# A change to a kernel

A Trainium2 kernel in Tile for eight cores. Each change is traced through the code before it is run; then its result is given, and at the end why.

## The inputs

From the reference program:

~~~python
D_MODEL = 1024
BATCH = 1
SEQ = 256
DEPTH = 2
CHUNK = 64
Q_BLOCK = 128
HEAD_DIM = 64
A_HEADS = 8
A_KV_HEADS = 2
A_WINDOW = 128
A_WINDOW_CHUNKS = A_WINDOW // CHUNK
B_HEADS = 8
FORGET_BIAS_INIT = 2.0
C_HEADS = D_MODEL // (2 * HEAD_DIM)
A_Q = A_HEADS * HEAD_DIM
A_KV = A_KV_HEADS * HEAD_DIM
B_W = B_HEADS * HEAD_DIM
EVEN_IN = A_Q + 2 * A_KV + 3 * B_W + B_HEADS
EVEN_MIX = A_Q + B_W
C_QK = 2 * C_HEADS * HEAD_DIM
C_V = C_HEADS * 2 * HEAD_DIM
ODD_IN = 2 * C_QK + C_V
D_FF = 2816
N_EXPERTS = 8
TOP_K = 2
D_FF_EXPERT = 3584
MOE_BLOCK = 256
N_EVEN = (DEPTH + 1) // 2
N_ODD = DEPTH // 2
ALPHA = (2.0 * DEPTH) ** 0.25
BETA = (8.0 * DEPTH) ** -0.25
LN_EPS = 1e-5
RMS_EPS = 1e-5
NEG_INF = -1e30
kernel_name = "hybrid_swa_fox_diffattn_moe_deepnorm"
_drawn_inputs = setup_float32
def setup_float32(seed: int = 0) -> dict:
    key = jax.random.key(0)
    ks = iter(jax.random.split(key, 32))
    def nrm(shape, scale):
        return scale * jax.random.normal(next(ks), shape, jnp.float32)
    D = D_MODEL
    return {
        "x": nrm((BATCH, SEQ, D), 1.0),
        "e_w_in": nrm((N_EVEN, D, EVEN_IN), D ** -0.5),
        "e_b_forget": FORGET_BIAS_INIT + nrm((N_EVEN, B_HEADS), 0.1),
        "e_sinks": nrm((N_EVEN, A_HEADS), 0.5),
        "e_w_out": nrm((N_EVEN, EVEN_MIX, D), BETA * EVEN_MIX ** -0.5),
        "e_ln1_g": 1.0 + nrm((N_EVEN, D), 0.02),
        "e_ln1_b": nrm((N_EVEN, D), 0.02),
        "e_w_gate": nrm((N_EVEN, D, D_FF), D ** -0.5),
        "e_w_up": nrm((N_EVEN, D, D_FF), D ** -0.5),
        "e_w_down": nrm((N_EVEN, D_FF, D), BETA * D_FF ** -0.5),
        "e_ln2_g": 1.0 + nrm((N_EVEN, D), 0.02),
        "e_ln2_b": nrm((N_EVEN, D), 0.02),
        "o_w_in": nrm((N_ODD, D, ODD_IN), D ** -0.5),
        "o_lambda_q1": nrm((N_ODD, HEAD_DIM), 0.1),
        "o_lambda_k1": nrm((N_ODD, HEAD_DIM), 0.1),
        "o_lambda_q2": nrm((N_ODD, HEAD_DIM), 0.1),
        "o_lambda_k2": nrm((N_ODD, HEAD_DIM), 0.1),
        "o_subln_g": 1.0 + nrm((N_ODD, 2 * HEAD_DIM), 0.02),
        "o_w_out": nrm((N_ODD, C_V, D), BETA * C_V ** -0.5),
        "o_ln1_g": 1.0 + nrm((N_ODD, D), 0.02),
        "o_ln1_b": nrm((N_ODD, D), 0.02),
        "o_w_router": nrm((N_ODD, D, N_EXPERTS), D ** -0.5),
        "o_w_gate": nrm((N_ODD, N_EXPERTS, D, D_FF_EXPERT), D ** -0.5),
        "o_w_up": nrm((N_ODD, N_EXPERTS, D, D_FF_EXPERT), D ** -0.5),
        "o_w_down": nrm((N_ODD, N_EXPERTS, D_FF_EXPERT, D), BETA * D_FF_EXPERT ** -0.5),
        "o_ln2_g": 1.0 + nrm((N_ODD, D), 0.02),
        "o_ln2_b": nrm((N_ODD, D), 0.02),
    }
def setup_float32(seed=0):
    import zlib
    import numpy as np
    out = dict(_drawn_inputs(seed))
    spreads = {}
    factors = {'e_b_forget': 64.0,
     'e_sinks': 8.0,
     'o_lambda_q1': 3.264,
     'o_lambda_k1': 5.007,
     'o_lambda_q2': 3.233,
     'o_lambda_k2': 4.407,
     'o_subln_g': 7.521,
     'o_ln2_g': 7.793,
     'o_ln2_b': 7.844}
    for name, (base, spread) in spreads.items():
        noise = np.random.default_rng([zlib.crc32(name.encode()), seed]).standard_normal(out[name].shape)
        drawn = base * np.exp(spread * noise) if base else spread * noise
        out[name] = __import__('jax').numpy.asarray(drawn.astype(out[name].dtype))
    for name, factor in factors.items():
        out[name] = (out[name] * factor).astype(out[name].dtype)
    return out
def setup_inputs():
    return {k: jnp.asarray(v).astype(jnp.bfloat16) for k, v in setup_float32(0).items()}
~~~

## The kernel

This version passes the check below. Parts that the changes do not touch are left out, as marked.

~~~python
import math
import ml_dtypes
import numpy as np
import concourse.bass as bass
from concourse import mybir
F32 = mybir.dt.float32
BF = mybir.dt.bfloat16
ACT = mybir.ActivationFunctionType
ALU = mybir.AluOpType
AX = mybir.AxisListType
RG = [list(range(8))]
# ... lines 12 to 17 stand in the diff
    return {
        "e_w_gate": (None, None, c),
        "e_w_up": (None, None, c),
        "e_w_down": (None, c, None),
        "o_w_gate": (None, None, None, c),
        "o_w_up": (None, None, None, c),
        "o_w_down": (None, None, c, None),
    }
def _tables():
    i = np.arange(128)[:, None]
    t = {}
    q = np.concatenate([np.zeros(128), np.ones(256)]).astype(int)
    k = np.concatenate([np.arange(128), np.arange(256)])
    qq = q[None, :] * 128 + i
    kk = k[None, :]
    dist = np.abs(qq - kk).astype(np.float32)
    cq, ck = qq // 64, kk // 64
    t["da"] = np.where((ck == cq) | (ck == cq - 1), -dist, NEG)
    t["dc"] = np.where(ck <= cq, -dist, NEG)
    t["mb"] = np.where(kk <= qq, 0.0, NEG)
    t["u0"] = (i <= kk).astype(np.float32)
    u1 = ((i + 128) <= kk).astype(np.float32)
    t["u1"] = u1[:, 256:384]
    t["id"] = np.eye(128, dtype=np.float32)
    sel = np.zeros((128, 2, 32), np.float32)
    for p in range(128):
# ... lines 44 to 89 stand in the diff
        wkk = st([128, 8, 128], BF, "wk")
# ... lines 91 to 158 stand in the diff
                cc.wait_inc(cc.sems[0], inc, acquire=[dst])
        def mm(o, l, r, start, stop, **kw):
            return nc.tensor.matmul(o, lhsT=l, rhs=r, start=start, stop=stop, **kw)
        def softmax_rows(S, extra=None):
            m = wk.tile([128, 2], F32, name="m")
            nc.vector.reduce_max(out=m[:, 0:1], in_=S[:, 0:128], axis=AX.X)
            nc.vector.reduce_max(out=m[:, 1:2], in_=S[:, 128:384], axis=AX.X)
            nb = wk.tile([128, 2], F32, name="nb")
            if extra is not None:
                nc.vector.tensor_scalar(out=nb[:], in0=m[:], scalar1=extra, scalar2=-0.125, op0=ALU.max, op1=ALU.mult)
            else:
                nc.vector.tensor_scalar(out=nb[:], in0=m[:], scalar1=-0.125, scalar2=None, op0=ALU.mult)
            l = wk.tile([128, 2], F32, name="l")
            P = wk.tile([128, 384], BF, name="P")
            nc.scalar.activation(P[:, 0:128], S[:, 0:128], ACT.Exp, bias=nb[:, 0:1], scale=0.125, accum_out=l[:, 0:1])
            nc.scalar.activation(P[:, 128:384], S[:, 128:384], ACT.Exp, bias=nb[:, 1:2], scale=0.125, accum_out=l[:, 1:2])
            return P, l, nb
        def transpose3(Pn):
            T = ps(BF)
            nc.tensor.transpose(T[:, 0:128], Pn[:, 0:128], ident)
            nc.tensor.transpose(T[:, 128:256], Pn[:, 128:256], ident)
            nc.tensor.transpose(T[:, 256:384], Pn[:, 256:384], ident)
# ... lines 181 to 191 stand in the diff
            mv = st([128, 2], F32, name + "m")
            nc.vector.tensor_copy(mv[:], pst[:, 0:2])
            m2 = st([128, 1], F32, name + "m2")
            nc.vector.scalar_tensor_tensor(out=m2[:], in0=mv[:, 0:1], scalar=mv[:, 0:1], in1=mv[:, 1:2], op0=ALU.mult, op1=ALU.subtract)
            nc.vector.tensor_scalar(out=m2[:], in0=m2[:], scalar1=-1.0, scalar2=EPS, op0=ALU.mult, op1=ALU.add)
            lnv = st([128, 1], F32, name + "lv")
# ... lines 198 to 211 stand in the diff
            T = ps(BF)
            nc.tensor.transpose(T[:, 0:128], y16[:, 0:128], ident)
            nc.tensor.transpose(T[:, 128:256], y16[:, 128:256], ident)
# ... lines 215 to 221 stand in the diff
            return g[:, :, k, :].rearrange("p r (b t) -> p b r t", b=2)
        def outproj(ot, w, name):
            og = st([128, 8, 32], BF, name + "og")
            exchange(og[:], ot[:], rearrange="R p (S x) -> S p R x")
            z = ps()
            for r in range(8):
                for q in range(4):
                    mm(z[q * 32:q * 32 + 32, 0:256], og[:, r, :], w[:, r, q * 256:(q + 1) * 256], r == 0, r == 7,
# ... lines 230 to 236 stand in the diff
                for q in range(4):
# ... lines 238 to 244 stand in the diff
        skf = st([128, 1], F32, "skf")
# ... lines 246 to 252 stand in the diff
                nc.tensor.transpose(T[:, k * 128:(k + 1) * 128], xs[:, b, k * 128:(k + 1) * 128], ident)
            Tv = T[:].rearrange("p (k t) -> p k t", k=8)
            nc.vector.tensor_copy(xT[:, 0:4, b * 128:(b + 1) * 128], Tv[:, 0:4])
# ... lines 256 to 262 stand in the diff
            for k in range(8):
                mm(pq[:, 0:256], wq_[:, k, :], mov(k), k == 0, k == 7)
            nc.vector.tensor_copy(qz_[0:64, 0], pq[0:64, 0:256])
            nc.scalar.copy(qz_[64:128, 1], pq[64:128, 0:256])
            pk = ps()
            for k in range(8):
                mm(pk[:, 0:256], wk_[:, k, :], mov(k), k == 0, k == 7)
            kk = st([128, 256], BF, name + "kk")
            nc.vector.tensor_copy(kk[:], pk[:, 0:256])
            v = st([128, 2, 128], BF, name + "v")
            pvs = []
            if stat is None:
                pv = ps()
                for k in range(8):
                    mm(pv[:, 0:256], wv_[:, k, :], mov(k), k == 0, k == 7)
                vt = st([128, 256], BF, name + "vt")
                nc.scalar.copy(vt[:], pv[:, 0:256])
                TV = ps(BF)
                for b in range(2):
                    nc.tensor.transpose(TV[:, b * 128:(b + 1) * 128], vt[:, b * 128:(b + 1) * 128], ident)
# ... lines 283 to 317 left out
        for c0, c1, kn in ((0, 128, 128), (128, 384, 256)):
# ... lines 319 to 325 left out
            mm(SB[:, c0:c1], lbc(llo, 0), tab("u0", c0, c1), False, True)
        ot = st([128, 256], BF, "ot")
        otv = ot[:].rearrange("p (s b t) -> p b s t", s=8, b=2)
        for hd, S in ((0, SA), (1, SB)):
            P, l, nb = softmax_rows(S, sk8[:, 0:1] if hd == 0 else None)
            if hd == 0:
                es = wk.tile([128, 2], F32, name="es")
                nc.scalar.activation(es[:], nb[:], ACT.Exp, bias=skf[:, 0:1])
                nc.vector.tensor_add(l[:], l[:], es[:])
            r = wk.tile([128, 2], F32, name="r")
            nc.vector.reciprocal(r[:], l[:])
            Pn = wk.tile([128, 384], BF, name="Pn")
            nc.vector.tensor_scalar(out=Pn[:, 0:128], in0=P[:, 0:128], scalar1=r[:, 0:1], scalar2=None, op0=ALU.mult)
            nc.vector.tensor_scalar(out=Pn[:, 128:384], in0=P[:, 128:384], scalar1=r[:, 1:2], scalar2=None, op0=ALU.mult)
            PT = transpose3(Pn)
            O = ps()
            mm(O[:, 0:128], v[:, 0], PT[:, 0:128], True, True)
            mm(O[:, 128:256], v[:, 0], PT[:, 128:256], True, False)
            mm(O[:, 128:256], v[:, 1], PT[:, 256:384], False, True)
            a, b = hd * 64, hd * 64 + 64
            nc.scalar.copy(otv[a:b], O[a:b, 0:256].rearrange("p (b s t) -> p b s t", b=2, s=8))
        z = outproj(ot, wo, "p0")
        x1f, x1b = layernorm(z[:, 0:256], xr[:], *ln["e_ln1"], "l1")
# ... lines 349 to 361 stand in the diff
            pgu = ps()
            for k in range(8):
                mm(pgu[0:n, 0:256], fg[:, k, m * 128:m * 128 + n], movT(x1T, k), k == 0, k == 7)
# ... lines 365 to 371 stand in the diff
                for m in range(3):
                    n = 128 if m < 2 else 96
                    mm(py[:], hT[0:n, m, b * 128:(b + 1) * 128], fd[0:n, m, h * 512:(h + 1) * 512], m == 0, m == 2)
                if h == 0:
                    nc.vector.tensor_copy(yp[:, b, h * 512:(h + 1) * 512], py[:])
# ... lines 377 to 382 stand in the diff
        nc.vector.tensor_mul(lp[:, 0], lamv[:, 0], lamv[:, 1])
        nc.vector.tensor_mul(lp[:, 1], lamv[:, 2], lamv[:, 3])
        ls = st([128, 2], F32, "ls")
        nc.vector.reduce_sum(out=ls[:], in_=lp[:], axis=AX.X)
        le = st([128, 2], F32, "le")
        nc.scalar.activation(le[:], ls[:], ACT.Exp)
        nlam = st([128, 1], F32, "nlam")
        nc.vector.tensor_sub(nlam[:], le[:, 1:2], le[:, 0:1])
        nc.vector.tensor_scalar(out=nlam[:], in0=nlam[:], scalar1=-LAM_INIT, scalar2=None, op0=ALU.add)
        sgf = st([128, 1], F32, "sgf")
        nc.vector.tensor_scalar(out=sgf[:], in0=sg[:], scalar1=1.0 - LAM_INIT, scalar2=None, op0=ALU.mult)
        kk, v, _ = qkv(lambda k: movT(x2T, k),
                       None,
                       wq1, wk1, wv1, 128, qz1, "c")
        Ps = []
        for i in range(2):
            S = ps()
            for c0, c1, kn in ((0, 128, 128), (128, 384, 256)):
                q0 = 0 if c0 == 0 else 128
                mm(S[:, c0:c1], sident[:], tab("dc", c0, c1), True, False)
                mm(S[:, c0:c1], qz1[:, i, q0:q0 + 128], kk[:, 0:kn], False, True)
            P, l, nb = softmax_rows(S)
            r = wk.tile([128, 2], F32, name="r")
# ... lines 406 to 412 left out
        for sl, j in ((slice(0, 128), 0), (slice(128, 384), 1)):
            nc.vector.tensor_scalar(out=Pa[:, sl], in0=P1[:, sl], scalar1=r1[:, j:j + 1], scalar2=None, op0=ALU.mult)
            nc.vector.scalar_tensor_tensor(out=Pn[:, sl], in0=P2[:, sl], scalar=r2[:, j:j + 1], in1=Pa[:, sl], op0=ALU.mult, op1=ALU.add)
        PT = transpose3(Pn)
        O = ps()
        mm(O[:, 0:128], PT[:, 0:128], v[:, 0], True, True)
        mm(O[:, 128:256], PT[:, 128:256], v[:, 0], True, False, skip_group_check=True)
        mm(O[:, 128:256], PT[:, 256:384], v[:, 1], False, True, skip_group_check=True)
        ss = st([128, 2], F32, "ss")
        oj = st([128, 256], F32, "oj")
        for b in range(2):
            nc.scalar.activation(oj[:, b * 128:(b + 1) * 128], O[:, b * 128:(b + 1) * 128], ACT.Square, accum_out=ss[:, b:b + 1])
        nc.vector.tensor_scalar(out=ss[:], in0=ss[:], scalar1=1.0 / 128.0, scalar2=EPS, op0=ALU.mult, op1=ALU.add)
        sl_ = st([128, 2], F32, "sl")
        nc.scalar.activation(sl_[:], ss[:], ACT.Ln)
        sr_ = st([128, 2], F32, "sr")
        nc.scalar.activation(sr_[:], sl_[:], ACT.Exp, scale=-0.5)
        on = st([128, 2, 128], BF, "on")
        for b in range(2):
            nc.vector.tensor_scalar(out=on[:, b], in0=O[:, b * 128:(b + 1) * 128], scalar1=sr_[:, b:b + 1], scalar2=None, op0=ALU.mult)
        T = ps(BF)
        for b in range(2):
            nc.tensor.transpose(T[:, b * 128:(b + 1) * 128], on[:, b], ident)
        ot1 = st([128, 256], BF, "ot1")
# ... lines 437 to 444 stand in the diff
        x3Tf = st([128, 2, 128], F32, "x3Tf")
        nc.vector.tensor_copy(x3Tf[:], TF[:, 0:256].rearrange("p (h c) -> p h c", h=2))
        wrf = st([128, 8, 8], F32, "wrf")
        nc.vector.tensor_copy(wrf[:], wr[:])
        pl = ps()
# ... lines 450 to 526 stand in the diff
                p0 = q * 32 + b * 16
                eng = nc.sync if (q * 2 + b) % 2 else nc.scalar
                eng.dma_start(out=out[0, b * 128:(b + 1) * 128, q * 256:(q + 1) * 256].rearrange("(r t) f -> t r f", r=8),
                              in_=og[p0:p0 + 16])
~~~

## The check

Each version is built for the chip and then run in the instruction-level simulator with its race detector on. The run must end, and the outputs must be finite and agree with the reference within bounds. A version can fail by a data race, a semaphore race, a deadlock, NaN or inf, wrong values, a read of memory that it has not written, or a refusal by the build. The simulator fills memory that was never written with NaN and refuses most reads of bytes that still belong to an earlier tile. Tile gives a tile its slot at its first write; tiles of one tag take their slots in the order in which the code first writes them, while other ready work may be reordered; a deadlock over slots is found when the kernel is built. The race detector takes semaphore waits and drains, with what follows from them, as order. Queue order serves between TensorE's matmuls and transposes, except in the row-tile case below; on another engine it does not order a compute instruction's write after an earlier compute instruction's read, whatever the distance. It also counts as data races, when nothing orders them, two engines on one PSUM bank and 32-partition quadrant, reads included; two matmuls from different row tiles of one tiling mode into one bank and quadrant; and two Pool instructions in which different Q7 cores both read or both write the same 16 partitions, the cores being counted from each operand's start partition. A wait on an engine's compute instruction covers its earlier compute instructions. Most reads of SBUF or PSUM bytes last written under another tensor's name are refused, padding included.

## Change 1, to the kernel above

~~~diff
--- before.py
+++ after.py
@@ -12,6 +12,7 @@
 ALPHA = 4.0 ** 0.25
 EPS = 1e-5
 NEG = -1e30
+DEPTH = 3
 LAM_INIT = 0.8 - 0.6 * math.exp(-0.3)
 def input_shard_spec():
     c = ("core_a", "core_b", "hbm")
@@ -44,46 +45,82 @@
         for b in range(2):
             sel[p, b, b * 16 + p % 16] = 1.0
     t["sel"] = sel.reshape(128, 64)
+    t["su"] = (i < np.arange(128)[None, :]).astype(np.float32)
+    t["one"] = np.ones((128, 128), np.float32)
     return t
 def kernel(tc, ins, outs):
     nc = tc.nc
     tabs = _tables()
-    order = ["id", "da", "dc", "mb", "u0", "u1", "sel"]
-    offs, off = {}, 0
-    for n in order:
-        offs[n] = (off, tabs[n].shape[1])
-        off += tabs[n].shape[1]
-    cbf = np.concatenate([tabs[n] for n in order], axis=1).astype(ml_dtypes.bfloat16)
-    cbf_d = nc.inline_tensor(cbf, name="cbf_table")
+    groups = (("id", "da", "mb", "u0", "u1", "sel"), ("dc", "su", "one"))
+    offs, widths, drams = {}, [], []
+    for gi, g in enumerate(groups):
+        off = 0
+        for n in g:
+            offs[n] = (gi, off, tabs[n].shape[1])
+            off += tabs[n].shape[1]
+        widths.append(off)
+        arr = np.concatenate([tabs[n] for n in g], axis=1).astype(ml_dtypes.bfloat16)
+        drams.append(nc.inline_tensor(arr, name=f"cbf_table{gi}"))
     p = np.arange(128)
     blk = ((p[:, None] % 32) == (p[None, :] % 32)).astype(np.float32) / 1024.0
     cf = np.concatenate([blk, np.eye(128, dtype=np.float32)], axis=1)
     cf_d = nc.inline_tensor(cf, name="cf_table")
     slopes = np.broadcast_to((8.0 * 2.0 ** -(np.arange(8) + 1.0))[:, None, None], (8, 128, 1)).astype(np.float32)
     sl_d = nc.inline_tensor(np.ascontiguousarray(slopes), name="slope_table")
+    io_d = nc.inline_tensor(np.broadcast_to(np.arange(512, dtype=np.float16), (128, 512)).copy(), name="iota_table")
+    scan_a = np.ones((128, 16), np.float32)
+    scan_a[:, 0] = 0
+    scan_a[:, 8] = 0
+    small = np.concatenate([np.broadcast_to(np.arange(8, dtype=np.float32), (128, 8)), scan_a], axis=1)
+    sm_d = nc.inline_tensor(np.ascontiguousarray(small), name="small_table")
     x_in = ins["x"]
     out = outs[0]
-    pid = nc.sync.partition_id()
     cnt = [0]
-    with tc.sbuf_pool(name="sb", bufs=1) as sb, tc.sbuf_pool(name="wk", bufs=2) as wk, \
-            tc.sbuf_pool(name="moe", bufs=1) as mw, tc.psum_pool(name="ps", bufs=8) as pp:
+    SYNC_DEP = mybir.DependencyInfo(mybir.DependencyClass.Sync, mybir.DependencyReason.DATA)
+    from contextlib import ExitStack
+    with ExitStack() as stk:
+        sb = stk.enter_context(tc.sbuf_pool(name="sb", bufs=1))
+        mw = stk.enter_context(tc.sbuf_pool(name="moe", bufs=4))
+        early = ExitStack()
+        eb = early.enter_context(tc.sbuf_pool(name="early", bufs=1, side="right"))
+        wk = early.enter_context(tc.sbuf_pool(name="wk", bufs=2, side="right"))
+        l0 = ExitStack()
+        ea_ = l0.enter_context(tc.sbuf_pool(name="layer0", bufs=1, side="right"))
+        cur = [ea_]
+        pp = early.enter_context(tc.psum_pool(name="ps", bufs=8))
         def ps(dt=F32):
             cnt[0] += 1
             return pp.tile([128, 512 if dt == F32 else 1024], dt, name=f"ps{cnt[0]}", tag="ps")
-        def st(shape, dt=F32, name=None):
+        def pt(pool, shape, dt, name, tag=None):
             cnt[0] += 1
-            return sb.tile(shape, dt, name=(name or "t") + str(cnt[0]))
+            nm = (name or "t") + str(cnt[0])
+            return pool.tile(shape, dt, name=nm, tag=tag or nm)
+        def st(shape, dt=F32, name=None, tag=None):
+            return pt(cur[0], shape, dt, name, tag)
+        def et(shape, dt=F32, name=None, tag=None):
+            return pt(eb, shape, dt, name, tag)
+        def gt(shape, dt=F32, name=None):
+            return pt(sb, shape, dt, name)
+        bulks = []
+        def bulk(o, i):
+            inst = nc.sync.dma_start(out=o, in_=i)
+            if len(bulks) >= DEPTH:
+                tc.add_manual_dep(inst.ins, bulks[-DEPTH].ins.name, SYNC_DEP, reason="bulk load depth")
+            bulks.append(inst)
+            return inst
         nc.scalar.preload_act_table_set("natural_log_exp_and_others")
-        cb = st([128, off], BF, "cb")
-        xs = st([128, 2, 1024], BF, "x")
+        pid = nc.sync.partition_id()
+        pida = nc.scalar.partition_id()
+        cbs = [gt([128, w], BF, "cb") for w in widths]
+        xs = st([128, 2, 1024], BF, "x", "xs")
         for b in range(2):
             nc.sync.dma_start(out=xs[:, b], in_=x_in[0, b * 128:(b + 1) * 128, :])
-        nc.sync.dma_start(out=cb[:], in_=cbf_d[:, :])
-        cfs = st([128, 256], F32, "cf")
-        slp = st([128, 1], F32, "slp")
+        nc.scalar.dma_start(out=cbs[0][:], in_=drams[0][:, :])
+        cfs = gt([128, 256], F32, "cf")
+        slp = gt([128, 1], F32, "slp")
         def tab(n, a=0, b=None):
-            o, w = offs[n]
-            return cb[:, o + a:o + (w if b is None else b)]
+            gi, o, w = offs[n]
+            return cbs[gi][:, o + a:o + (w if b is None else b)]
         ident = tab("id")
         w0 = ins["e_w_in"][0]
         wq = st([128, 8, 128], BF, "wq")
@@ -91,68 +128,87 @@
         wv = st([128, 8, 129], BF, "wv")
         def wslice(col, n):
             return w0[:, bass.ds(col, n)].rearrange("(k p) f -> p k f", p=128)
-        kvp = pid // 4
         with nc.allow_non_contiguous_dma(reason="head columns"):
             nc.sync.dma_start(out=wq[:, :, 0:64], in_=wslice(pid * 64, 64))
-            nc.sync.dma_start(out=wq[:, :, 64:128], in_=wslice(pid * 64 + 768, 64))
-            nc.sync.dma_start(out=wkk[:, :, 0:64], in_=wslice(kvp * 64 + 512, 64))
-            nc.sync.dma_start(out=wkk[:, :, 64:128], in_=wslice(pid * 64 + 1280, 64))
-            nc.sync.dma_start(out=wv[:, :, 0:64], in_=wslice(kvp * 64 + 640, 64))
-            nc.sync.dma_start(out=wv[:, :, 64:128], in_=wslice(pid * 64 + 1792, 64))
+            nc.scalar.dma_start(out=wq[:, :, 64:128], in_=wslice(pida * 64 + 768, 64))
+            nc.sync.dma_start(out=wkk[:, :, 0:64], in_=wslice(pid // 4 * 64 + 512, 64))
+            nc.scalar.dma_start(out=wkk[:, :, 64:128], in_=wslice(pida * 64 + 1280, 64))
+            nc.sync.dma_start(out=wv[:, :, 0:64], in_=wslice(pid // 4 * 64 + 640, 64))
+            nc.scalar.dma_start(out=wv[:, :, 64:128], in_=wslice(pida * 64 + 1792, 64))
             nc.sync.dma_start(out=wv[:, :, 128:129], in_=wslice(pid + 2304, 1))
             sk = st([128, 1], BF, "sk")
-            nc.sync.dma_start(out=sk[:], in_=ins["e_sinks"][0:1, bass.ds(pid, 1)].to_broadcast([128, 1]))
+            nc.scalar.dma_start(out=sk[:], in_=ins["e_sinks"][0:1, bass.ds(pida, 1)].to_broadcast([128, 1]))
             fbb = st([128, 1], BF, "fbb")
             nc.sync.dma_start(out=fbb[:], in_=ins["e_b_forget"][0:1, bass.ds(pid, 1)].to_broadcast([128, 1]))
-            nc.sync.dma_start(out=slp[:], in_=sl_d[bass.ds(pid, 1)].rearrange("o p x -> (o p) x"))
-        nc.sync.dma_start(out=cfs[:], in_=cf_d[:, :])
+            nc.scalar.dma_start(out=slp[:], in_=sl_d[bass.ds(pida, 1)].rearrange("o p x -> (o p) x"))
+        wo = st([128, 8, 1024], BF, "wo")
+        bulk(wo[0:64], ins["e_w_out"][0, 0:512].rearrange("(r p) f -> p r f", p=64))
+        bulk(wo[64:128], ins["e_w_out"][0, 512:1024].rearrange("(r p) f -> p r f", p=64))
+        xr = st([128, 256], BF, "xr")
+        for q in range(4):
+            nc.scalar.dma_start(out=xr[q * 32:q * 32 + 32, :],
+                                in_=x_in[0].rearrange("(b n) f -> b n f", b=2)[:, bass.ds(pida * 16, 16), q * 256:(q + 1) * 256])
+        nc.gpsimd.dma_start(out=cfs[:], in_=cf_d[:, :])
         blk4 = cfs[:, 0:128]
         identf = cfs[:, 128:256]
-        wo = st([128, 8, 1024], BF, "wo")
-        nc.sync.dma_start(out=wo[0:64], in_=ins["e_w_out"][0, 0:512].rearrange("(r p) f -> p r f", p=64))
-        nc.sync.dma_start(out=wo[64:128], in_=ins["e_w_out"][0, 512:1024].rearrange("(r p) f -> p r f", p=64))
-        xr = st([128, 256], BF, "xr")
-        for q in range(4):
-            for b in range(2):
-                nc.sync.dma_start(out=xr[q * 32 + b * 16:q * 32 + b * 16 + 16, :],
-                                  in_=x_in[0, bass.ds(pid * 16 + b * 128, 16), q * 256:(q + 1) * 256])
         def ln_load(n):
-            t = st([128, 256], BF, "ln")
-            for q in range(4):
-                nc.scalar.dma_start(out=t[q * 32:q * 32 + 32, :],
-                                    in_=ins[n][0:1, q * 256:(q + 1) * 256].to_broadcast([32, 256]))
+            t = gt([128, 256], BF, "ln")
+            src = ins[n][0].rearrange("(q j) -> q j", q=4).unsqueeze(1).to_broadcast([4, 32, 256])
+            nc.gpsimd.dma_start(out=t[:], in_=src)
             return t
         ln = {}
-        for n in ["e_ln1", "e_ln2", "o_ln1", "o_ln2"]:
+        for n in ["e_ln1", "e_ln2"]:
             ln[n] = (ln_load(n + "_g"), ln_load(n + "_b"))
-        fg = st([128, 8, 352], BF, "fg")
+        fg = st([128, 8, 352], BF, "fg", "fg")
         fu = st([128, 8, 352], BF, "fu")
         fd = st([128, 3, 1024], BF, "fd")
-        nc.sync.dma_start(out=fg[:], in_=ins["e_w_gate"][0].rearrange("(k p) f -> p k f", p=128))
-        nc.sync.dma_start(out=fu[:], in_=ins["e_w_up"][0].rearrange("(k p) f -> p k f", p=128))
-        nc.sync.dma_start(out=fd[:, 0:2], in_=ins["e_w_down"][0, 0:256].rearrange("(k p) f -> p k f", p=128))
-        nc.sync.dma_start(out=fd[0:96, 2], in_=ins["e_w_down"][0, 256:352])
+        bulk(fg[:], ins["e_w_gate"][0].rearrange("(k p) f -> p k f", p=128))
+        bulk(fu[:], ins["e_w_up"][0].rearrange("(k p) f -> p k f", p=128))
+        bulk(fd[:, 0:2], ins["e_w_down"][0, 0:256].rearrange("(k p) f -> p k f", p=128))
+        bulk(fd[0:96, 2], ins["e_w_down"][0, 256:352])
         w1 = ins["o_w_in"][0]
-        wq1 = st([128, 8, 128], BF, "wq1")
-        wk1 = st([128, 8, 128], BF, "wk1")
-        wv1 = st([128, 8, 128], BF, "wv1")
+        wq1 = et([128, 8, 128], BF, "wq1")
+        wk1 = et([128, 8, 128], BF, "wk1")
+        wv1 = et([128, 8, 128], BF, "wv1")
         def wslice1(col, n):
             return w1[:, bass.ds(col, n)].rearrange("(k p) f -> p k f", p=128)
-        nc.sync.dma_start(out=wq1[:, :, 0:64], in_=wslice1(pid * 64, 64))
-        nc.sync.dma_start(out=wq1[:, :, 64:128], in_=wslice1(pid * 64 + 512, 64))
-        nc.sync.dma_start(out=wk1[:, :, 0:64], in_=wslice1(pid * 64 + 1024, 64))
-        nc.sync.dma_start(out=wk1[:, :, 64:128], in_=wslice1(pid * 64 + 1536, 64))
-        nc.sync.dma_start(out=wv1[:], in_=wslice1(pid * 128 + 2048, 128))
-        wo1 = st([128, 8, 1024], BF, "wo1")
-        nc.sync.dma_start(out=wo1[:], in_=ins["o_w_out"][0].rearrange("(r p) f -> p r f", p=128))
-        lamv = st([128, 4, 64], BF, "lamv")
+        bulk(wq1[:, :, 0:64], wslice1(pid * 64, 64))
+        bulk(wq1[:, :, 64:128], wslice1(pid * 64 + 512, 64))
+        bulk(wk1[:, :, 0:64], wslice1(pid * 64 + 1024, 64))
+        bulk(wk1[:, :, 64:128], wslice1(pid * 64 + 1536, 64))
+        bulk(wv1[:], wslice1(pid * 128 + 2048, 128))
+        wo1 = et([128, 8, 1024], BF, "wo1")
+        for i in range(4):
+            bulk(wo1[:, 2 * i:2 * i + 2], ins["o_w_out"][0, 256 * i:256 * i + 256].rearrange("(r p) f -> p r f", p=128))
+        nc.gpsimd.dma_start(out=cbs[1][:], in_=drams[1][:, :])
+        lamv = et([128, 4, 64], BF, "lamv")
         for i, n in enumerate(["o_lambda_q1", "o_lambda_k1", "o_lambda_q2", "o_lambda_k2"]):
-            nc.scalar.dma_start(out=lamv[:, i], in_=ins[n][0:1, :].to_broadcast([128, 64]))
-        sg = st([128, 1], BF, "sg")
-        wr = st([128, 8, 8], BF, "wr")
+            nc.gpsimd.dma_start(out=lamv[:, i], in_=ins[n][0:1, :].to_broadcast([128, 64]))
+        sg = et([128, 1], BF, "sg")
+        wr = et([128, 8, 8], BF, "wr")
         with nc.allow_non_contiguous_dma(reason="small"):
-            nc.scalar.dma_start(out=sg[:], in_=ins["o_subln_g"][0].rearrange("(p o) -> p o", o=1))
-            nc.scalar.dma_start(out=wr[:], in_=ins["o_w_router"][0].rearrange("(k p) e -> p k e", p=128))
+            nc.gpsimd.dma_start(out=sg[:], in_=ins["o_subln_g"][0].rearrange("(p o) -> p o", o=1))
+            nc.gpsimd.dma_start(out=wr[:], in_=ins["o_w_router"][0].rearrange("(k p) e -> p k e", p=128))
+        for n in ["o_ln1", "o_ln2"]:
+            ln[n] = (ln_load(n + "_g"), ln_load(n + "_b"))
+        iota = gt([128, 512], mybir.dt.float16, "iota")
+        nc.gpsimd.dma_start(out=iota[:], in_=io_d[:, :])
+        smt = gt([128, 24], F32, "smt")
+        nc.gpsimd.dma_start(out=smt[:], in_=sm_d[:, :])
+        wts = {}
+        def moe_load(pool, e):
+            g = pool.tile([128, 8, 448], BF, name="mg")
+            u = pool.tile([128, 8, 448], BF, name="mu")
+            dn = pool.tile([128, 4, 1024], BF, name="md")
+            nc.gpsimd.memset(dn[0:64, 3], 0.0)
+            for hf in range(2):
+                bulk(g[:, hf * 4:hf * 4 + 4], ins["o_w_gate"][0, e].rearrange("(k p) f -> p k f", p=128)[:, hf * 4:hf * 4 + 4])
+                bulk(u[:, hf * 4:hf * 4 + 4], ins["o_w_up"][0, e].rearrange("(k p) f -> p k f", p=128)[:, hf * 4:hf * 4 + 4])
+            bulk(dn[:, 0:3], ins["o_w_down"][0, e, 0:384].rearrange("(k p) f -> p k f", p=128))
+            bulk(dn[64:128, 3], ins["o_w_down"][0, e, 384:448])
+            wts[e] = (g, u, dn)
+        for e in range(4):
+            moe_load(mw, e)
         def exchange(dst, src, **pat):
             with tc.collective(replica_groups=RG, shared_outs=[dst], sems=1) as cc:
                 inc = cc.remote_dma_broadcast_einops(dst, src, remote_sem=cc.sems[0], **pat)
@@ -181,11 +237,11 @@
             PT = wk.tile([128, 384], BF, name="PT")
             nc.vector.tensor_copy(PT[:], T[:, 0:384])
             return PT
-        def layernorm(z, resid, lg, lb, name, want32=True, out_bf=True):
-            zz = st([128, 256], F32, name + "z")
+        def layernorm(z, resid, lg, lb, name, want32=True, out_bf=True, keep=None, lnt=None):
+            zz = (lnt or et)([128, 256], F32, name + "z", "zz")
             s = st([128, 2], F32, name + "s")
             nc.vector.scalar_tensor_tensor(out=zz[:], in0=resid, scalar=ALPHA, in1=z, op0=ALU.mult, op1=ALU.add, accum_out=s[:, 0:1])
-            junk = st([128, 256], F32, name + "j")
+            junk = (lnt or et)([128, 256], F32, name + "j", "lj")
             nc.scalar.activation(junk[:], zz[:], ACT.Square, accum_out=s[:, 1:2])
             pst = ps()
             mm(pst[:, 0:2], blk4, s[:], True, True)
@@ -198,14 +254,14 @@
             nc.scalar.activation(lnv[:], m2[:], ACT.Ln)
             rs = st([128, 1], F32, name + "rs")
             nc.scalar.activation(rs[:], lnv[:], ACT.Exp, scale=-0.5)
-            t1 = st([128, 256], F32, name + "t1")
+            t1 = (lnt or et)([128, 256], F32, name + "t1", "lt")
             nc.vector.scalar_tensor_tensor(out=t1[:], in0=zz[:], scalar=mv[:, 0:1], in1=lg[:], op0=ALU.subtract, op1=ALU.mult)
             y16 = y32 = None
             if out_bf:
-                y16 = st([128, 256], BF, name + "yb")
+                y16 = (keep or et)([128, 256], BF, name + "yb")
                 nc.vector.scalar_tensor_tensor(out=y16[:], in0=t1[:], scalar=rs[:, 0:1], in1=lb[:], op0=ALU.mult, op1=ALU.add)
             if want32:
-                y32 = st([128, 256], F32, name + "yf")
+                y32 = (keep or et)([128, 256], F32, name + "yf")
                 nc.vector.scalar_tensor_tensor(out=y32[:], in0=t1[:], scalar=rs[:, 0:1], in1=lb[:], op0=ALU.mult, op1=ALU.add)
             return y32, y16
         def to_T(y16, name):
@@ -215,7 +271,7 @@
             pay = st([128, 8, 32], BF, name + "pay")
             nc.vector.tensor_copy(pay[:].rearrange("p (q h) t -> p h q t", h=2),
                                   T[:, 0:256].rearrange("p (h q t) -> p h q t", h=2, q=4))
-            g = st([128, 8, 8, 32], BF, name + "g")
+            g = st([128, 8, 8, 32], BF, name + "g", "xT")
             exchange(g[:], pay[:], repeat="R p k t -> S p R k t")
             return g
         def movT(g, k):
@@ -230,7 +286,7 @@
                        tile_position=(0, q * 32))
             return z
         def reduce_tokens(yp, name):
-            r = st([128, 2, 1024], BF, name + "r")
+            r = st([128, 2, 1024], BF, name + "r", "fg")
             exchange(r[:], yp[:], rearrange="R (S t) b f -> S (R t) b f")
             z = ps()
             for b in range(2):
@@ -238,7 +294,7 @@
                     mm(z[q * 32:q * 32 + 32, 0:256], tab("sel", b * 32, b * 32 + 32), r[:, b, q * 256:(q + 1) * 256],
                        b == 0, b == 1, tile_position=(0, q * 32))
             return z
-        sident = st([128, 128], BF, "sid")
+        sident = et([128, 128], BF, "sid")
         nc.vector.tensor_scalar(out=sident[:], in0=ident, scalar1=slp[:, 0:1], scalar2=None, op0=ALU.mult)
         sk8 = st([128, 1], F32, "sk8")
         nc.vector.tensor_scalar(out=sk8[:], in0=sk[:], scalar1=8.0, scalar2=None, op0=ALU.mult)
@@ -246,7 +302,7 @@
         nc.vector.tensor_copy(skf[:], sk[:])
         fbf = st([128, 1], F32, "fbf")
         nc.vector.tensor_copy(fbf[:], fbb[:])
-        xT = st([128, 8, 256], BF, "xT")
+        xT = st([128, 8, 256], BF, "xT", "xT")
         for b in range(2):
             T = ps(BF)
             for k in range(8):
@@ -256,7 +312,7 @@
             nc.scalar.copy(xT[:, 4:8, b * 128:(b + 1) * 128], Tv[:, 4:8])
         qz = st([128, 2, 256], BF, "qz")
         nc.gpsimd.memset(qz[:], 0.0)
-        qz1 = st([128, 2, 256], BF, "qz1")
+        qz1 = et([128, 2, 256], BF, "qz1")
         nc.gpsimd.memset(qz1[:], 0.0)
         def qkv(mov, stat, wq_, wk_, wv_, vcols, qz_, name):
             pq = ps()
@@ -349,13 +405,8 @@
         x1T = to_T(x1b, "x1")
         def swiglu_h(hdst, pg, pu, n):
             e = wk.tile([128, 256], F32, name="se")
-            nc.scalar.activation(e[0:n], pg, ACT.Exp, scale=-1.0)
-            nc.vector.tensor_scalar(out=e[0:n], in0=e[0:n], scalar1=1.0, scalar2=None, op0=ALU.add)
-            r = wk.tile([128, 256], F32, name="sr")
-            nc.vector.reciprocal(r[0:n], e[0:n])
-            s = wk.tile([128, 256], F32, name="ss")
-            nc.vector.tensor_mul(s[0:n], r[0:n], pg)
-            nc.vector.tensor_mul(hdst, s[0:n], pu)
+            nc.scalar.activation(e[0:n], pg, ACT.Silu)
+            nc.vector.tensor_mul(hdst, e[0:n], pu)
         hT = st([128, 3, 256], BF, "hT")
         for m in range(3):
             n = 128 if m < 2 else 96
@@ -365,7 +416,7 @@
             for k in range(8):
                 mm(pgu[0:n, 256:512], fu[:, k, m * 128:m * 128 + n], movT(x1T, k), k == 0, k == 7, skip_group_check=True)
             swiglu_h(hT[0:n, m], pgu[0:n, 0:256], pgu[0:n, 256:512], n)
-        yp = st([128, 2, 1024], BF, "yp")
+        yp = st([128, 2, 1024], BF, "yp", "xs")
         for b in range(2):
             for h in range(2):
                 py = ps()
@@ -377,6 +428,11 @@
                 else:
                     nc.scalar.copy(yp[:, b, h * 512:(h + 1) * 512], py[:])
         z = reduce_tokens(yp, "f0")
+        cur[0] = eb
+        l0.close()
+        mw2 = stk.enter_context(tc.sbuf_pool(name="moe2", bufs=2, reuse_waits="tile"))
+        for e in (4, 5):
+            moe_load(mw2, e)
         x2f, x2b = layernorm(z[:, 0:256], x1f[:], *ln["e_ln2"], "l2")
         x2T = to_T(x2b, "x2")
         lp = st([128, 2, 64], F32, "lp")
@@ -437,8 +493,7 @@
         nc.scalar.activation(ot1[:].rearrange("p (s b t) -> p b s t", s=8, b=2),
                              T[:, 0:256].rearrange("p (b s t) -> p b s t", b=2, s=8), ACT.Copy, scale=sgf[:, 0:1])
         z = outproj(ot1, wo1, "p1")
-        x3f, x3b = layernorm(z[:, 0:256], x2f[:], *ln["o_ln1"], "l3")
-        x3T = to_T(x3b, "x3")
+        x3f, x3b = layernorm(z[:, 0:256], x2f[:], *ln["o_ln1"], "l3", keep=gt)
         TF = ps()
         nc.tensor.transpose(TF[:, 0:128], x3f[:, 0:128], identf)
         nc.tensor.transpose(TF[:, 128:256], x3f[:, 128:256], identf)
@@ -450,77 +505,197 @@
         for k in range(8):
             q, h = k // 2, k % 2
             mm(pl[0:32, 0:8], x3Tf[:, h, q * 32:(q + 1) * 32], wrf[:, k, :], k == 0, k == 7)
-        lg32 = st([32, 8], F32, "lg32")
+        lg32 = gt([32, 8], F32, "lg32")
         nc.vector.tensor_copy(lg32[:], pl[0:32, 0:8])
-        lg = st([128, 2, 8], F32, "lg")
-        exchange(lg[:], lg32[:], repeat="R (b t) e -> S (R t) b e", sizes=dict(b=2, t=16))
-        W = st([128, 2, 8], BF, "W")
-        iota8 = st([128, 8], F32, "iota8")
+        lg = gt([128, 2, 8], F32, "lg")
+        x3g = gt([128, 2, 4, 256], BF, "x3g")
+        with tc.collective(replica_groups=RG, shared_outs=[x3g[:], lg[:]], sems=2) as cc:
+            inc = 0
+            for q in range(4):
+                inc += cc.remote_dma_broadcast_einops(x3g[:, :, q], x3b[q * 32:q * 32 + 32, :], remote_sem=cc.sems[0],
+                                                      repeat="R (b t) j -> S (R t) b j", sizes=dict(b=2, t=16))
+            i2 = cc.remote_dma_broadcast_einops(lg[:], lg32[:], remote_sem=cc.sems[1],
+                                                repeat="R (b t) e -> S (R t) b e", sizes=dict(b=2, t=16))
+            cc.wait_inc(cc.sems[1], i2, acquire=[lg[:]])
+            cc.wait_inc(cc.sems[0], inc, acquire=[x3g[:]])
+        early.close()
+        mt = stk.enter_context(tc.sbuf_pool(name="mt", bufs=1, reuse_waits="tile"))
+        mk = stk.enter_context(tc.sbuf_pool(name="mk", bufs=2, reuse_waits="tile"))
+        zp = stk.enter_context(tc.psum_pool(name="zp", bufs=1, reuse_waits="tile"))
+        for e in (6, 7):
+            moe_load(mw, e)
+        Z = [zp.tile([128, 4, 256], F32, name=f"Z{i}") for i in range(4)]
+        zi = [0]
+        def zt():
+            zi[0] += 1
+            return Z[(zi[0] - 1) % 4]
+        def rt(shape, dt, name, tag=None):
+            return pt(mt, shape, dt, name, tag)
+        mx = rt([128, 2, 8], F32, "mx")
+        ix = rt([128, 2, 8], mybir.dt.uint32, "ix")
+        for b in range(2):
+            nc.vector.max_with_indices(mx[:, b], ix[:, b], lg[:, b])
+        ixf = rt([128, 2, 2], F32, "ixf")
+        nc.vector.tensor_copy(ixf[:], ix[:, :, 0:2])
+        m01 = rt([128, 2, 2, 8], F32, "m01")
+        nc.vector.tensor_tensor(out=m01[:].rearrange("p b k e -> p (b k) e"),
+                                in0=smt[:, 0:8].unsqueeze(1).to_broadcast([128, 4, 8]),
+                                in1=ixf[:].rearrange("p b k -> p (b k)").unsqueeze(2).to_broadcast([128, 4, 8]), op=ALU.is_equal)
+        M = rt([128, 2, 8], BF, "M")
+        nc.vector.tensor_tensor(out=M[:], in0=m01[:, :, 0], in1=m01[:, :, 1], op=ALU.add)
+        inc_ = rt([128, 16], F32, "inc")
+        nc.vector.tensor_tensor_scan(inc_[:], smt[:, 8:24], M[:].rearrange("p b e -> p (b e)"), 0.0, ALU.mult, ALU.add)
+        M2 = rt([128, 2, 8], BF, "M2")
+        nc.vector.tensor_sub(M2[:].rearrange("p b e -> p (b e)"), inc_[:], M[:].rearrange("p b e -> p (b e)"))
+        rp = zt()
+        su, one = tab("su"), tab("one")
+        rpf = rp[:].rearrange("p a b -> p (a b)")
+        def acc(c, terms):
+            for i, (l, r) in enumerate(terms):
+                mm(rpf[:, c:c + 8], l, r, i == 0, i == len(terms) - 1)
+        cntt = [(one, M[:, 0]), (one, M[:, 1])]
+        stt = [(one, M2[:, 0]), (one, M2[:, 1])]
+        acc(32, cntt)
+        acc(40, stt)
+        acc(0, [(su, M[:, 0])])
+        acc(8, [(one, M[:, 0]), (su, M[:, 1])])
+        acc(16, [(su, M[:, 0])] + stt)
+        acc(24, [(one, M[:, 0]), (su, M[:, 1])] + stt)
+        rv = rt([128, 48], F32, "rv")
+        nc.vector.tensor_copy(rv[:], rpf[:, 0:48])
+        ireg = rt([1, 16], mybir.dt.int32, "ireg")
+        nc.vector.tensor_scalar(out=ireg[:, 0:8], in0=rv[0:1, 32:40], scalar1=1.0, scalar2=None, op0=ALU.max)
+        nc.vector.tensor_copy(ireg[:, 8:16], rv[0:1, 40:48])
+        rk = rt([128, 2, 8], F32, "rk")
+        rkf = rk[:].rearrange("p b e -> p (b e)")
+        nc.vector.scalar_tensor_tensor(out=rkf, in0=rv[:, 0:16], scalar=1.0, in1=M[:].rearrange("p b e -> p (b e)"), op0=ALU.add, op1=ALU.mult)
+        nc.vector.tensor_scalar(out=rkf, in0=rkf, scalar1=-1.0, scalar2=None, op0=ALU.add)
+        d = rt([128, 2], F32, "d")
+        nc.vector.tensor_sub(d[:], mx[:, :, 1], mx[:, :, 0])
+        ed = rt([128, 2], F32, "ed")
+        nc.scalar.activation(ed[:], d[:], ACT.Exp)
+        gk = rt([128, 2, 2], F32, "gk")
+        nc.vector.tensor_scalar(out=gk[:, :, 0], in0=ed[:], scalar1=1.0, scalar2=None, op0=ALU.add)
+        nc.vector.reciprocal(gk[:, :, 0], gk[:, :, 0])
+        nc.vector.tensor_mul(gk[:, :, 1], gk[:, :, 0], ed[:])
+        pr = rt([128, 2, 2, 8], F32, "pr")
+        nc.vector.tensor_tensor(out=pr[:], in0=m01[:], in1=rv[:, 16:32].rearrange("p (b e) -> p b e", b=2).unsqueeze(2).to_broadcast([128, 2, 2, 8]), op=ALU.mult)
+        pk = rt([128, 4], F32, "pk")
+        nc.vector.reduce_sum(out=pk[:], in_=pr[:].rearrange("p b k e -> p (b k) e"), axis=AX.X)
+        ysA = rt([128, 4, 768], BF, "ysA")
+        ysB = rt([128, 4, 768], BF, "ysB")
+        sils = [rt([128, 2, 256], BF, f"sil{i}") for i in range(2)]
+        for t in sils:
+            nc.gpsimd.memset(t[:], 0.0)
+        Xs = {}
+        def gather(e):
+            nP = nc.tensor.value_load(ireg[0:1, e:e + 1], min_val=1, max_val=256)
+            sP = nc.tensor.shape_register(e)
+            nc.tensor.move_shape([sP], [[(1, nP)]])
+            nA = nc.scalar.value_load(ireg[0:1, e:e + 1], min_val=1, max_val=256)
+            sA = nc.scalar.shape_register(e)
+            nc.scalar.move_shape([sA], [[(1, nA), (256, 2)]])
+            nD = nc.vector.value_load(ireg[0:1, e:e + 1], min_val=1, max_val=256)
+            sD = nc.vector.shape_register(e)
+            nc.vector.move_shape([sD], [[(1, nD), (256, 2)]])
+            P = mk.tile([128, 2, 256], BF, name="Pe")
+            for b in range(2):
+                nc.vector.tensor_scalar(out=P[:, b], in0=iota[:, 0:256], scalar1=rk[:, b, e:e + 1], scalar2=None, op0=ALU.is_equal)
+            xe = mk.tile([128, 8, 256], BF, name="xe")
+            for hf in range(2):
+                zx = zt()
+                for k4 in range(4):
+                    k = hf * 4 + k4
+                    q, h = k // 2, k % 2
+                    for b in range(2):
+                        mm(zx[:, k4].shape_from_register(sP), x3g[:, b, q, h * 128:(h + 1) * 128],
+                           P[:, b].shape_from_register(sP), b == 0, b == 1, skip_group_check=True)
+                for j in range(2):
+                    o_, i_ = xe[:, hf * 4 + j * 2:hf * 4 + j * 2 + 2], zx[:, j * 2:j * 2 + 2]
+                    if hf == 0:
+                        nc.scalar.activation(o_.shape_from_register(sA), i_.shape_from_register(sA), ACT.Copy)
+                    else:
+                        nc.vector.tensor_copy(o_.shape_from_register(sD), i_.shape_from_register(sD))
+            Xs[e] = (xe, sP, sA)
+        hs = {}
+        def gateup(e):
+            xe, sP, sA = Xs[e]
+            g, u, dn = wts[e]
+            h = mk.tile([128, 4, 256], BF, name="h")
+            for mp in range(2):
+                zg = zt()
+                for j in range(2):
+                    mc = min((mp * 2 + j) * 128, 320)
+                    for w, o in ((g, j), (u, 2 + j)):
+                        for k in range(8):
+                            mm(zg[:, o].shape_from_register(sP), w[:, k, mc:mc + 128],
+                               xe[:, k].shape_from_register(sP), k == 0, k == 7, skip_group_check=True)
+                s_ = sils[mp][:]
+                nc.scalar.activation(s_.shape_from_register(sA), zg[:, 0:2].shape_from_register(sA), ACT.Silu)
+                nc.vector.tensor_mul(h[:, mp * 2:mp * 2 + 2], s_, zg[:, 2:4])
+            hs[e] = h
+        def down(e):
+            xe, sP, sA = Xs[e]
+            g, u, dn = wts[e]
+            h = hs[e]
+            oA = nc.scalar.value_load(ireg[0:1, 8 + e:9 + e], min_val=0, max_val=512)
+            oD = nc.vector.value_load(ireg[0:1, 8 + e:9 + e], min_val=0, max_val=512)
+            for hf in range(2):
+                zy = zt()
+                for k4 in range(4):
+                    k = hf * 4 + k4
+                    for m in range(4):
+                        mm(zy[:, k4].shape_from_register(sP), dn[:, m, k * 128:(k + 1) * 128],
+                           h[:, m].shape_from_register(sP), m == 0, m == 3, skip_group_check=True)
+                if hf == 0:
+                    nc.scalar.copy(ysA[:, :, bass.ds(oA, 256)], zy[:])
+                else:
+                    nc.vector.tensor_copy(ysB[:, :, bass.ds(oD, 256)], zy[:])
+        gather(0)
         for e in range(8):
-            nc.gpsimd.memset(iota8[:, e:e + 1], float(e))
-        for b in range(2):
-            mx = st([128, 8], F32, "mx")
-            ix = st([128, 8], mybir.dt.uint32, "ix")
-            nc.vector.max_with_indices(mx[:], ix[:], lg[:, b])
-            ixf = st([128, 2], F32, "ixf")
-            nc.vector.tensor_copy(ixf[:], ix[:, 0:2])
-            d = st([128, 1], F32, "d")
-            nc.vector.tensor_sub(d[:], mx[:, 1:2], mx[:, 0:1])
-            ed = st([128, 1], F32, "ed")
-            nc.scalar.activation(ed[:], d[:], ACT.Exp)
-            g0 = st([128, 1], F32, "g0")
-            nc.vector.tensor_scalar(out=g0[:], in0=ed[:], scalar1=1.0, scalar2=None, op0=ALU.add)
-            nc.vector.reciprocal(g0[:], g0[:])
-            g1 = st([128, 1], F32, "g1")
-            nc.vector.tensor_mul(g1[:], g0[:], ed[:])
-            m0 = st([128, 8], F32, "m0")
-            m1 = st([128, 8], F32, "m1")
-            nc.vector.tensor_scalar(out=m0[:], in0=iota8[:], scalar1=ixf[:, 0:1], scalar2=g0[:, 0:1], op0=ALU.is_equal, op1=ALU.mult)
-            nc.vector.tensor_scalar(out=m1[:], in0=iota8[:], scalar1=ixf[:, 1:2], scalar2=g1[:, 0:1], op0=ALU.is_equal, op1=ALU.mult)
-            nc.vector.tensor_add(W[:, b], m0[:], m1[:])
-        wts = []
-        for e in range(8):
-            g = mw.tile([128, 8, 448], BF, name="mg")
-            u = mw.tile([128, 8, 448], BF, name="mu")
-            dn = mw.tile([112, 4, 1024], BF, name="md")
-            for hf in range(2):
-                nc.sync.dma_start(out=g[:, hf * 4:hf * 4 + 4], in_=ins["o_w_gate"][0, e].rearrange("(k p) f -> p k f", p=128)[:, hf * 4:hf * 4 + 4])
-                nc.sync.dma_start(out=u[:, hf * 4:hf * 4 + 4], in_=ins["o_w_up"][0, e].rearrange("(k p) f -> p k f", p=128)[:, hf * 4:hf * 4 + 4])
-                nc.sync.dma_start(out=dn[:, hf * 2:hf * 2 + 2], in_=ins["o_w_down"][0, e].rearrange("(k p) f -> p k f", p=112)[:, hf * 2:hf * 2 + 2])
-            wts.append((g, u, dn))
-        accs = [st([128, 2, 1024], F32, "acc")]
-        for e in range(8):
-            g, u, dn = wts[e]
-            pg_ = ps()
-            for b in range(2):
-                mm(pg_[:, b * 128:(b + 1) * 128], W[:, b, e:e + 1].to_broadcast([128, 128]), ident, True, True, skip_group_check=True)
-            gb = wk.tile([128, 256], F32, name="gb")
-            nc.scalar.copy(gb[:], pg_[:, 0:256])
-            hm = wk.tile([112, 4, 256], BF, name="hm")
-            for m in range(4):
-                pgu = ps()
-                for k in range(8):
-                    mm(pgu[0:112, 0:256], g[:, k, m * 112:(m + 1) * 112], movT(x3T, k), k == 0, k == 7)
-                for k in range(8):
-                    mm(pgu[0:112, 256:512], u[:, k, m * 112:(m + 1) * 112], movT(x3T, k), k == 0, k == 7, skip_group_check=True)
-                ht = wk.tile([112, 256], F32, name="ht")
-                swiglu_h(ht[:], pgu[0:112, 0:256], pgu[0:112, 256:512], 112)
-                nc.vector.tensor_mul(hm[:, m], ht[:], gb[0:112])
-            for b in range(2):
-                for h in range(2):
-                    py = ps()
-                    for m in range(4):
-                        mm(py[:], hm[:, m, b * 128:(b + 1) * 128], dn[:, m, h * 512:(h + 1) * 512], m == 0, m == 3)
-                    a_ = accs[0][:, b, h * 512:(h + 1) * 512]
-                    if e == 0:
-                        nc.vector.tensor_copy(a_, py[:])
-                    else:
-                        nc.vector.tensor_add(a_, a_, py[:])
-        ym = st([128, 2, 1024], BF, "ym")
-        nc.vector.tensor_copy(ym[:], accs[0][:])
+            gateup(e)
+            if e < 7:
+                gather(e + 1)
+            down(e)
+        G = rt([128, 4, 256], BF, "G")
+        zg = zt()
+        zgb = zg[:].rearrange("p a b -> p (a b)").bitcast(BF)
+        for b in range(2):
+            e0 = mk.tile([128, 512], BF, name="e0")
+            nc.vector.tensor_scalar(out=e0[:], in0=iota[:], scalar1=pk[:, 2 * b:2 * b + 1], scalar2=gk[:, b, 0:1], op0=ALU.is_equal, op1=ALU.mult)
+            e1 = mk.tile([128, 512], BF, name="e1")
+            nc.vector.tensor_scalar(out=e1[:], in0=iota[:], scalar1=pk[:, 2 * b + 1:2 * b + 2], scalar2=gk[:, b, 1:2], op0=ALU.is_equal, op1=ALU.mult)
+            nc.vector.tensor_add(e0[:], e0[:], e1[:])
+            for c in range(4):
+                nc.tensor.transpose(zgb[:, c * 256 + b * 128:c * 256 + b * 128 + 128], e0[:, c * 128:(c + 1) * 128], ident)
+        nc.scalar.copy(G[:].rearrange("p c t -> p (c t)"), zgb[:, 0:1024])
+        yt = rt([128, 4, 1024], BF, "yt")
+        zc = [zt(), zt()]
+        for c in range(4):
+            zz = zc[c // 2][:].rearrange("p a b -> p (a b)").bitcast(BF)[:, (c % 2) * 1024:(c % 2) * 1024 + 1024]
+            for k in range(8):
+                ysx = ysA if k < 4 else ysB
+                nc.tensor.transpose(zz[:, k * 128:(k + 1) * 128], ysx[:, k % 4, c * 128:(c + 1) * 128], ident)
+            if c % 2:
+                nc.scalar.copy(yt[:, c], zz)
+            else:
+                nc.vector.tensor_copy(yt[:, c], zz)
+        ym = rt([128, 2, 1024], BF, "ym")
+        for b in range(2):
+            zo = zt()
+            zof = zo[:].rearrange("p a b -> p (a b)")
+            for hh in range(2):
+                for c in range(4):
+                    mm(zof[:, hh * 512:hh * 512 + 512], G[:, c, b * 128:(b + 1) * 128], yt[:, c, hh * 512:hh * 512 + 512], c == 0, c == 3)
+                if hh:
+                    nc.scalar.copy(ym[:, b, 512:1024], zof[:, 512:1024])
+                else:
+                    nc.vector.tensor_copy(ym[:, b, 0:512], zof[:, 0:512])
+        ps = lambda dt=F32: zt()[:].rearrange("p a b -> p (a b)")
+        st = rt
         z = reduce_tokens(ym, "m")
-        _, y4 = layernorm(z[:, 0:256], x3f[:], *ln["o_ln2"], "l4", want32=False)
-        og = st([128, 8, 256], BF, "og")
+        _, y4 = layernorm(z[:, 0:256], x3f[:], *ln["o_ln2"], "l4", want32=False, keep=rt, lnt=rt)
+        og = rt([128, 8, 256], BF, "og")
         exchange(og[:], y4[:], repeat="R p f -> S p R f")
         for q in range(4):
             for b in range(2):
~~~

### Trace

1. Hunks in order.
- `DEPTH`, tables: `su`, `one` added; constants split into `cbs[0]` (1472 columns) and `cbs[1]` (640).
- Pools: `sb`, `moe` (bufs 4) on the left; `early`, `wk`, `layer0` on the right; PSUM `ps` moved into `early`.
- Loads spread over SP, ACT and Pool queues; `bulk` adds a dependency on the third bulk back.
- `ln_load` becomes one DMA; `moe_load` pads `dn` to 128 partitions.
- Layernorm, `to_T` and `reduce_tokens` get tags and pool arguments.
- SwiGLU uses `ACT.Silu`.
- `l0.close()`, then `moe2` (bufs 2) for experts 4, 5.
- x3 and logits exchanged with two semaphores; `early.close()`; pools `mt`, `mk`, PSUM `zp` with Z0..Z3.
- Router, gather, `gateup`, `down`, combine rewritten; `ps` and `st` rebound.

2. Tables. `tab` returns `cbs[gi][:, o+a:...]`. `u1` is sliced to 128 columns in both versions. `su` and `one` are in group 1, loaded by `nc.gpsimd.dma_start(out=cbs[1][:], ...)`. `dc` is read only in layer 1. Every name has a writer under its own tile.

3. `xr`: the single DMA reads `(b n) f -> b n f` at 16 rows from `pida * 16`, 2 by 16 by 256 into 32 partitions, b outermost. That is the old order `b*16 + t`. `ln_load` sends [4,32,256] to 128 partitions, q outermost, also the old layout.

4. Are the experts' slots a cycle? `moe` has four slots per tag, and e=6, 7 are loaded before `gateup(0)` in the code. Their first writes wait for experts 0 and 1 to be released. The memset for e=6 is on Pool and so are the `sils` memsets that `gateup(0)` needs. The sils memsets do not depend on that slot, and other ready work may be reordered ahead. The bulk chain points only backwards: e=6 waits on e=5's loads. No later expert is needed to finish expert 0, so no cycle is shown.

5. Space after `early.close()`, rounded to 32 bytes per tile. `sb`: 2944+1280+1024+32+4096+1024+96+512+1024+32+64+4096 = 16224. `moe`: 4 x (7168+7168+8192) = 90112. `moe2`: 45056. Left so far 151392.
`mt`: router small tiles 992, `ysA`/`ysB` 12288, `sils` 2048, `G` 2048, `yt` 8192, `ym` 4096, reduce 4096, layernorm 3744, `og` 4096, in all 41600. `mk`: (1024+4096+2048+1024+1024) x 2 = 18432. Total 211424 against about 212,800, so it fits by about 1,400. In the middle phase the printed `early` and `wk` tiles come to roughly 55 KiB at most beside 151392; some tiles there are in left-out lines, but the room is about 60 KiB.

6. Expert arithmetic. `mc=min((mp*2+j)*128, 320)` gives 0, 128, 256, 320. The last chunk repeats columns 320..383 in its first 64 rows; `nc.gpsimd.memset(dn[0:64, 3], 0.0)` nulls these in the down product, and rows 384..447 sit at 64..127. The sums agree, provided the repeated `h` rows are finite.

7. Router. `M` marks the two chosen experts per token; `inc_` is a scan with multiplier 0 at columns 0 and 8, so it resets per half; `M2` is the exclusive prefix. Counts land at 32..39, starts at 40..47, ranks at 0..15, positions at 16..31. All 48 columns are written before `rv` copies them. `one` sums each operand over partitions, so the start for expert e is the total of earlier counts. Groups in the bank run one after another, so a later `first_mm` clears only bits of finished groups.

8. PSUM layout of the new pool. Each Z is [128,4,256] fp32, 4 KiB, two banks; four Z cover all eight banks. These banks were the `ps` tiles before. No memset is issued to any Z. What does each Z hold under its own name? `rp` is Z0, written in columns 0..47. `gather(0)` takes Z1 and Z2, written through `shape_from_register(sP)`, only the first nP columns of each 256 block. Those reads use `sA`/`sD` with the same n, so they stay inside what was written.

9. `gateup(0)`: mp=0 takes Z3. The matmuls write `zg[:, o].shape_from_register(sP)`, that is columns 0..nP-1 of blocks 0, 1, 2, 3. The count comes from 512 assignments over eight experts, average 64, so nP is far below 256 unless every token picks expert 0. `nc.scalar.activation(s_.shape_from_register(sA), zg[:, 0:2].shape_from_register(sA), ACT.Silu)` is bounded by n. Then `nc.vector.tensor_mul(h[:, mp * 2:mp * 2 + 2], s_, zg[:, 2:4])` has no shape register: it reads all 256 columns of blocks 2 and 3.

10. Who wrote columns nP..255 of Z3's blocks 2 and 3? Under the name Z3, nobody: this is the first use of Z3. The last writers, if any, are `ps` tiles such as `pgu` or `py`. The zeroed `sils` tail covers only the other operand; it would turn finite leftovers into zero, but the bytes are still read. Most reads of bytes last written under another name are refused, and never-written bytes are NaN. `reuse_waits="tile"` orders reuse, and nothing printed shows it initialising the new tile.

11. The same reach occurs in mp=1 on Z0, whose blocks 2 and 3 were untouched by `rp`. In `down`, `nc.scalar.copy(ysA[:, :, bass.ds(oA, 256)], zy[:])` copies all 256 columns. Later experts overwrite the tail of each run, and start 512 + 256 = 768 stays in bounds, so values would be right; only the origin of the read bytes is at issue. `h` past nP is never used, since `down` bounds its moving operand by `sP`.

12. Combine. `zgb` is filled for all 1024 columns, 4 x 256; transposes write bf16 into unit-step pairs. `yt` reads columns 0..511 of `ysA`/`ysB`, covered by the runs. Rebinding `ps` and `st` alters the names the inner functions close over, so `reduce_tokens` and `layernorm` draw on `rt` and Z. The final layernorm passes `keep=rt, lnt=rt`, so closed pools are not touched.

13. Weighing. Layout, slots, space and router arithmetic close. The unbounded `tensor_mul` over `zg[:, 2:4]` meets unwritten Z3 columns on every schedule, before any output. Should leftovers be readable and finite, values would come out right, which is the remaining chance of a pass. The forecast is a refused read of bytes still belonging to a `ps` tile, in the first `gateup`.

Verdict before the run: it reads memory that it has not written, or goes out of bounds (chance of passing: 27 in 100).

### Result

The version read memory that it had not written, or went out of bounds.

~~~text
concourse.bass_interp.WorkerFailure: Worker process crashed during simulation: 1 (exit code 1), 2 (exit code 1), 3 (exit code 1), 4 (exit code 1), 5 (exit code 1), 6 (exit code 1), 7 (exit code 1), 8 (exit code 1)
Worker 1 raised RuntimeError: Attempt to read data for psum tensor Z3_866 (id: 42) accessed memory that's potentially conflicting with
- ps39_259 (line 93, id: 2)
- ps81_515 (line 93, id: 18)
- ps108_638 (line 93, 
~~~

## Trying a fix

Steps 9 to 11 found it: the refused tile Z3_866 is the first `gateup` tile, and ps39_259, ps81_515 and ps108_638 are `ps` tiles earlier in its banks. One full write of every Z also serves the unbounded `tensor_mul` on Z0 and both copies in `down`.

~~~diff
--- before.py
+++ after.py
@@ -526,4 +526,6 @@
             moe_load(mw, e)
         Z = [zp.tile([128, 4, 256], F32, name=f"Z{i}") for i in range(4)]
+        for z0 in Z:
+            nc.vector.memset(z0[:], 0.0)
         zi = [0]
         def zt():
~~~

Each Z becomes fully written under its own name, with finite zeros beyond the register-bounded columns, and later groups start with `start=True`, so the zeros change no result. The memsets take no space and wait only for older `ps` tiles, so no slot cycle arises. The risk is a fault further on that this refusal hid, in the dynamic `ysA` writes, the combine or the last exchanges. Chance of passing: 76 in 100.

The patched version passed the check.

The run confirms that defining all four Z tiles ends the refusal, and that the dynamic writes, the combine and the last exchanges hold; the patched version was not run on a chip. Its four Vector writes give the bytes read past nP a writer under the tile's own name, and each Z waits for older `ps` tiles. No output depends on those bytes, so the patch only quiets the check: the reads past nP remain. The forecast's "finite zeros beyond the register-bounded columns" fits first uses; later tails may hold earlier finite values. A bound by `sD` on `tensor_mul` was not tried.

## Why change 1 failed

The rule is the check's: most reads of bytes last written under another tensor's name are refused. Before the change, the `ps` tiles of the expert loop were written and read over the same static slices, such as `pgu[0:112, 0:256]`, so no read reached past its matmuls. The run-time count nP narrowed the matmuls' writes and the reads that carry `sA` or `sD`, but not the `tensor_mul` in `gateup` or the two copies in `down`. The message does not name the reading instruction; in the printed code the `tensor_mul` of `gateup(0)` is the first read of Z3 past nP.

On a chip the code shows no harm: `h` past nP is never read, because `down` bounds it by `sP`, and each run's surplus in `ysA` and `ysB` is overwritten by the next expert or lies past column 511.

The trace in hindsight. Steps 9 and 10 decided it, and they hold. Step 9's "far below 256" is a guess: 64 is only the average of 512 assignments over eight experts, and expert 0's count is not printed. The failure needs only nP below 256, which the message bears out.

Recounted and confirmed: 1472 and 640 table columns, 211424 bytes against about 212,800, and 512 + 256 = 768. The failing version already reached the simulator, so it was built: its tiles fit, and step 4's slots form no deadlock. The further reads in step 11, Z0 in `gateup` and `zy[:]` in `down`, are covered in the patched version.

To carry over. Where matmuls write a PSUM tile through a run-time shape register, check that every later read of it stays within the columns so written, or that the other bytes it reads were first written under the tile's own name, above all when its pool takes over another pool's banks.
